# A change to a kernel

A Trainium2 kernel in raw Bass. Each change is traced through the code before it is run; then its result is given, and at the end why.

## The inputs

From the reference program:

~~~python
D_MODEL = 1024
BATCH = 1
SEQ = 128
DEPTH = 1
DEC_BATCH = 1
DEC_SEQ = 1024
PAST_LEN = 128
GRID_W = 64
CONV_WIDTH = D_MODEL // 2
MLSTM_HEADS = 4
MLSTM_DH = (D_MODEL // 2) // MLSTM_HEADS
MLSTM_W = MLSTM_HEADS * MLSTM_DH
MLSTM_CHUNK = 64
N_DIRS = 2
IN_COLS = 3 * CONV_WIDTH + 4 * MLSTM_W + 2 * N_DIRS * MLSTM_HEADS
PEER_HEADS = 8
PEER_DQ = 256
PEER_NKEYS = 128
PEER_N = PEER_NKEYS * PEER_NKEYS
PEER_TOPK = 16
PEER_BLOCK = 128
EPS = 1e-6
kernel_name = 'hymba_shortconv_bimlstm_peer_dit_step'
_drawn_inputs = setup_inputs
def setup_inputs(seed: int = 0) -> dict:
    key = jax.random.key(seed)
    ks = jax.random.split(key, 24)
    nrm = jax.random.normal
    D = D_MODEL
    f = jnp.float32
    return {
        'x_prompt': nrm(ks[0], (BATCH, SEQ, D), f),
        'x_sample': nrm(ks[1], (DEC_BATCH, DEC_SEQ, D), f),
        'state_C': 0.5 * nrm(ks[2], (DEC_BATCH, DEPTH, N_DIRS, MLSTM_HEADS, MLSTM_DH, MLSTM_DH), f),
        'state_n': 0.5 * nrm(ks[3], (DEC_BATCH, DEPTH, N_DIRS, MLSTM_HEADS, MLSTM_DH), f),
        'state_m': nrm(ks[4], (DEC_BATCH, DEPTH, N_DIRS, MLSTM_HEADS), f),
        'c': nrm(ks[5], (DEC_BATCH, D), f),
        'c_ctx': nrm(ks[6], (D,), f),
        'w_ada': 0.5 * D ** -0.5 * nrm(ks[7], (DEPTH, D, 6 * D), f),
        'b_ada': 0.01 * nrm(ks[8], (DEPTH, 6 * D), f),
        'g_norm1': 1.0 + 0.01 * nrm(ks[9], (DEPTH, D), f),
        'w_in': D ** -0.5 * nrm(ks[10], (DEPTH, D, IN_COLS), f),
        'b_igate': 0.1 * nrm(ks[11], (DEPTH, N_DIRS, MLSTM_HEADS), f),
        'b_fgate': 3.0 + 0.1 * nrm(ks[12], (DEPTH, N_DIRS, MLSTM_HEADS), f),
        'conv_w': 3.0 ** -0.5 * nrm(ks[13], (DEPTH, 3, CONV_WIDTH), f),
        'conv_b': 0.01 * nrm(ks[14], (DEPTH, CONV_WIDTH), f),
        'g_mlstm': 1.0 + 0.01 * nrm(ks[15], (DEPTH, MLSTM_HEADS, MLSTM_DH), f),
        'w_out': D ** -0.5 * nrm(ks[16], (DEPTH, D, D), f),
        'g_norm2': 1.0 + 0.01 * nrm(ks[17], (DEPTH, D), f),
        'peer_wq': D ** -0.5 * nrm(ks[18], (DEPTH, D, PEER_HEADS * PEER_DQ), f),
        'peer_k1': (PEER_DQ // 2) ** -0.5 * nrm(ks[19], (DEPTH, PEER_NKEYS, PEER_DQ // 2), f),
        'peer_k2': (PEER_DQ // 2) ** -0.5 * nrm(ks[20], (DEPTH, PEER_NKEYS, PEER_DQ // 2), f),
        'peer_u': D ** -0.5 * nrm(ks[21], (DEPTH, PEER_N, D), f),
        'peer_v': 0.3 * nrm(ks[22], (DEPTH, PEER_N, D), f),
        'g_final': 1.0 + 0.01 * nrm(ks[23], (D,), f),
    }
def setup_inputs(seed=0):
    import zlib
    import numpy as np
    out = dict(_drawn_inputs(seed))
    spreads = {}
    factors = {'state_C': 33.956,
     'state_n': 51.495,
     'state_m': 22.08,
     'g_norm1': 2.841,
     'conv_b': 44.738,
     'g_mlstm': 64.0,
     'g_norm2': 60.64,
     'g_final': 32.042}
    for name, (base, spread) in spreads.items():
        noise = np.random.default_rng([zlib.crc32(name.encode()), seed]).standard_normal(out[name].shape)
        drawn = base * np.exp(spread * noise) if base else spread * noise
        out[name] = __import__('jax').numpy.asarray(drawn.astype(out[name].dtype))
    for name, factor in factors.items():
        out[name] = (out[name] * factor).astype(out[name].dtype)
    return out
~~~

## The kernel

This version passes the check below. Parts that the changes do not touch are left out, as marked.

~~~python
from contextlib import ExitStack
import concourse.bass as bass
from concourse import mybir
ALU = mybir.AluOpType
ACT = mybir.ActivationFunctionType
F32 = mybir.dt.float32
U32 = mybir.dt.uint32
X = mybir.AxisListType.X
P = 128
D = 1024
KC = D // P
NT = 9
TOK = NT * P
BANK = 512
HEADS = 4
# ... lines 16 to 19 left out
KEYS = 128
EPS = 1e-6
LOW = -1.0e30
DROPPED = -3.0e38
KINDS = 7
CG, XG, BG, Q, K, V, OG = range(KINDS)
GATES = 4 * HEADS
THIRDS = 3
THIRD = TOK // THIRDS
NEG_U_PARTS = ((0, 0, P + BANK), (32, P + BANK, TOK))
DECAY_PARTS = ((64, 0, P + BANK), (96, P + BANK, TOK))
TIME_ROWS = (0, 32, 64, 96)
def carry_wait(nc, t, engine):
    spot = t["carry"]
    if engine == "act":
        nc.scalar.copy(spot[:, 0:1], t["ident"][:, 0:1])
    elif engine == "pool":
# ... lines 37 to 42 stand in the diff
    FULL, MODS = 2, 3
    ROWS = 3 * 32 + 2
    HALF = KC // 2
    with ExitStack() as own:
        def sb(name, shape):
            return own.enter_context(nc.sbuf_tensor(name, shape, F32))
        def psum(name, shape):
# ... lines 50 to 68 stand in the diff
        mod_out = sem("mod_out")
        def condition(i):
            return min(i, 1)
        def place(i, k):
            return hT[:, k, i * P:(i + 1) * P]
        with nc.Block() as block:
            @block.sync
            def _(sp):
                sp.dma_start(cond[:], t["cond"]).then_inc(cond_in, 16)
                def load_piece(j):
                    if j >= SLOTS:
                        sp.wait_ge(piece_used, j - SLOTS + 1)
                    sp.dma_start(wada[:, j % SLOTS], t["w_ada"][j]).then_inc(piece_in[j % SLOTS], 16)
                def load_x(i):
                    sp.dma_start(xt[:, i], t["x"][i]).then_inc(x_in[i], 16)
                load_piece(0)
                load_piece(1)
                sp.dma_start(g1[:], t["g_norm1"]).then_inc(g1_in, 16)
                load_x(0)
                sp.wait_ge(mod_zeroed, 1)
                b_rows = t["b_ada"].rearrange("(j q n) -> q j n", q=4, n=P)
                for q in range(4):
                    sp.dma_start(mod[32 * q:32 * q + 2], b_rows[q].partition_broadcast(2)).then_inc(bias_in, 16)
                load_piece(2)
                load_x(1)
                load_piece(3)
                for i in range(2, NT):
                    load_x(i)
                for tensor, name in zip(gates, ("w_gate", "b_gate", "m0")):
# ... lines 98 to 103 stand in the diff
                    sp.dma_start(mod_rows[q], mod[32 * q:32 * q + 2]).then_inc(mod_out, 16)
                sp.wait_ge(mod_out, 64)
            @block.gpsimd
            def _(pool):
                nc.gpsimd.memset(mod[:], 0.0).then_inc(mod_zeroed, 1)
                nc.gpsimd.memset(ident[:], 1.0)
                pool.drain()
                nc.gpsimd.affine_select(out=ident[:], in_=ident[:], compare_op=ALU.is_equal, fill=0.0,
                                        base=0, pattern=[[-1, P]], channel_multiplier=1).then_inc(started, 1)
            @block.scalar
            def _(act):
                act.wait_ge(cond_in, 16)
                nc.scalar.activation(silu[:], cond[:], ACT.Silu).then_inc(silu_done, 1)
                def root(i):
                    act.wait_ge(meansq, i + 1)
                    nc.scalar.activation(st[:, i, 2:3], st[:, i, 1:2], ACT.Sqrt).then_inc(rooted, 1)
                def evict_low(i):
                    act.wait_ge(turned, i + 1)
                    c = condition(i)
                    for k in range(HALF):
                        last = nc.scalar.activation(place(i, k), ps[i % FULL][:, k], ACT.Identity,
                                                    bias=shift[:, k, c:c + 1], scale=gain[:, k, c:c + 1])
                    last.then_inc(low_evicted, 1)
# ... lines 127 to 129 left out
                for i in range(NT):
                    evict_low(i)
                    if i + 3 < NT:
                        root(i + 3)
            @block.tensor
            def _(pe):
                def multiply(j):
                    pe.wait_ge(piece_in[j % SLOTS], 16 * (j // SLOTS) + 16)
                    if j >= MODS:
                        pe.wait_ge(biased, j - MODS + 1)
                    for k in range(KC):
                        for q in range(4):
                            last = nc.tensor.matmul(ps_mod[j % MODS][32 * q:32 * q + 2, 0:P], silu[:, k, :],
# ... lines 143 to 145 left out
                def turn(i):
                    pe.wait_ge(scaled, i + 1)
                    if i >= FULL:
                        pe.wait_ge(low_evicted, i - FULL + 1)
                        pe.wait_ge(high_evicted, i - FULL + 1)
                    for k in range(KC):
                        last = nc.tensor.matmul(ps[i % FULL][:, k], xt[:, i, k * P:(k + 1) * P], diag[:, i],
                                                start=True, stop=True)
                    last.then_inc(turned, 1)
                pe.wait_ge(ps_zeroed, MODS)
                pe.wait_ge(silu_done, 1)
                multiply(0)
                multiply(1)
                turn(0)
                multiply(2)
                turn(1)
                multiply(3)
                for j in range(FIRST):
                    pe.wait_ge(biased, j + 1)
                    last = nc.tensor.transpose(ps_col[:, j, 0:ROWS], mod[0:ROWS, j, :], ident[0:ROWS, 0:ROWS])
                last.then_inc(columns_done, 1)
# ... lines 167 to 174 stand in the diff
                    dve.wait_ge(piece_used, j + 1)
                    nc.vector.tensor_tensor(mod[0:ROWS, j, :], ps_mod[j % MODS][0:ROWS, 0:P], mod[0:ROWS, j, :],
                                            ALU.add).then_inc(biased, 1)
                def scale(i):
                    dve.wait_ge(x_in[i], 16)
                    nc.vector.tensor_tensor_reduce(out=square[:], in0=xt[:, i], in1=xt[:, i], scale=1.0,
                                                   scalar=0.0, op0=ALU.mult, op1=ALU.add, accum_out=st[:, i, 0:1])
                    dve.drain()
                    nc.vector.tensor_scalar(st[:, i, 1:2], st[:, i, 0:1], 1.0 / D, EPS, ALU.mult,
                                            ALU.add).then_inc(meansq, 1)
                    dve.wait_ge(rooted, i + 1)
                    nc.vector.reciprocal(st[:, i, 3:4], st[:, i, 2:3])
                    dve.drain()
                    nc.vector.tensor_scalar(diag[:, i], ident[:], st[:, i, 3:4], None,
                                            ALU.mult).then_inc(scaled, 1)
                def evict_high(i):
                    dve.wait_ge(turned, i + 1)
                    c = condition(i)
                    for k in range(HALF, KC):
                        last = nc.vector.tensor_scalar(place(i, k), ps[i % FULL][:, k], gain[:, k, c:c + 1],
                                                       shift[:, k, c:c + 1], ALU.mult, ALU.add)
                    last.then_inc(high_evicted, 1)
                for j in range(MODS):
                    nc.vector.memset(ps_mod[j][:, 0:P], 0.0).then_inc(ps_zeroed, 1)
# ... lines 199 to 202 left out
                scale(0)
                scale(1)
                bias(2)
                bias(3)
                scale(2)
                dve.wait_ge(g1_in, 16)
                dve.wait_ge(columns_done, 1)
                for j in range(2):
                    ks = slice(4 * j, 4 * j + 4)
                    column = ps_col[:, j, :].rearrange("p (q r) -> p q r", r=32)[:, :, 0:2]
                    nc.vector.tensor_copy(shift[:, ks], column)
                for j in range(2):
                    ks = slice(4 * j, 4 * j + 4)
                    column = ps_col[:, 2 + j, :].rearrange("p (q r) -> p q r", r=32)[:, :, 0:2]
                    nc.vector.scalar_tensor_tensor(out=gain[:, ks], in0=column, scalar=1.0,
                                                   in1=g1[:, ks].unsqueeze(2).to_broadcast([P, 4, 2]),
# ... lines 219 to 224 stand in the diff
                        scale(i + 3)
                    if i:
                        bias(i + 3)
def mod_vector(t, cond, v):
    return t["mod"][cond, v * D:(v + 1) * D].partition_broadcast(P)
def context_stage(nc, ctx, t, ident, hT, gates, s, room, cx, og0, cg0):
    W = DH + 1
    HD = HEADS * DH
    NL = NT - 1
    ORDER = (3, 2, 1, 0)
    wg, gb, m0 = gates
    w, qT, kT, vT = s["w"], s["qT"], s["kT"], s["vT"]
    times, cols, masks, select = s["times"], s["cols"], s["masks"], s["select"]
    conv, gm = s["conv"], s["gm"]
    h2 = s["ch2"]
    with ExitStack() as own:
        def sb(name, shape, dt=F32):
            return own.enter_context(nc.sbuf_tensor(name, shape, dt))
        def psum(name, shape):
            return own.enter_context(nc.psum_tensor(name, shape, F32))
        def sem(name):
            return ctx.enter_context(nc.semaphore(name))
# ... lines 247 to 255 left out
        chunks = lambda a: a.rearrange("h (c n) -> h c n", c=NT)
        chunks_of = lambda a: a.rearrange("h (c n) -> h c n", n=P)
        cp = room[:, 11 * TOK:11 * TOK + KINDS * HD].rearrange("p (i h n) -> p i h n", i=KINDS, h=HEADS)
        ktok, sT, hsum = (sb(n, [P, HEADS, P])[:] for n in ("ctx_ktok", "ctx_sT", "ctx_hsum"))
        vtok = sb("ctx_vtok", [P, HEADS, W])[:]
        seen = vT[:].rearrange("p (d h n) -> p d h n", d=2, h=HEADS)
        kw = kT[:].rearrange("p (d h n) -> p d h n", d=2, h=HEADS)
        h2T = sb("ctx_h2T", [P, KC, P])
        cat = h2T[:]
        new, tmp = sb("new", [P, 2, HEADS, W]), sb("ctx_tmp", [P, HEADS, P])
        ends, newm = sb("ends", [HEADS, 3, NT]), sb("newm", [HEADS, 2])
        den, st = sb("ctx_den", [P, 2, HEADS]), sb("ctx_st", [P, 4])
        qs, sc = sb("ctx_qs", [P, 2, 2, P]), sb("ctx_sc", [P, 2, KEYS])
        keys = sb("ctx_keys", [P, 2, KEYS])
        val, ind = sb("ctx_val", [P, 2, TOPK]), sb("ctx_ind", [P, 2, TOPK], U32)
        work = sb("ctx_work", [P, 2 * TOPK * TOPK])
        cand, cand2 = work[:, 0:TOPK * TOPK], work[:, TOPK * TOPK:]
        sc2 = work[:, TOPK * TOPK:].rearrange("p (s k) -> p s k", s=2)
        onehot = work[:].rearrange("p (k j) -> p k j", j=TOPK)
        best, pos = sb("ctx_best", [P, TOPK]), sb("ctx_pos", [P, TOPK], U32)
# ... lines 276 to 287 stand in the diff
            return four[:, b:b + 2, 0:2 * W].rearrange("p b (h n) -> p b h n", h=2)
# ... lines 289 to 296 stand in the diff
        sides_done, sides_taken = sem("c_sides_done"), sem("c_sides_taken")
        spread, argued, exped = sem("c_spread"), sem("c_argued"), sem("c_exped")
        weighted, ready = sem("c_weighted"), sem("c_ready")
        kv_done, kv_taken, num_done, num_taken = sem("c_kv_done"), sem("c_kv_taken"), sem("c_num_done"), sem("c_num_taken")
        h_meansq, h_rooted, h_ready, h_turned = sem("c_h_meansq"), sem("c_h_rooted"), sem("c_h_ready"), sem("c_h_turned")
        cat_ready, mixed, mix_read = sem("c_cat_ready"), sem("c_mixed"), sem("c_mix_read")
        meansq, rooted, normed, turned, h2T_ready = (sem(n) for n in ("c_meansq", "c_rooted", "c_normed", "c_turned",
                                                                     "c_h2T_ready"))
        wq_in, q_done, q_copied = t["piece_in"], sem("c_q_done"), sem("c_q_copied")
        WQ_BASE = 3 * 16
        s_done, s_copied, sc_read = sem("c_s_done"), sem("c_s_copied"), sem("c_sc_read")
        chosen, softened = sem("c_chosen"), sem("c_softened")
        first_done, first_taken = sem("c_first_done"), sem("c_first_taken")
        state_out = sem("c_state_out")
        late, late_in = t["late"], t["x_in"][0]
        with nc.Block() as block:
            @block.sync
            def _(sp):
                for n, h in enumerate(ORDER):
# ... lines 316 to 323 stand in the diff
                        sp.dma_start(h2[:], t["g_norm2"].partition_broadcast(P)).then_inc(vec_in, 16)
                sp.wait_ge(g_args, 2)
                sp.dma_start(t["new_m"], newm[:]).then_inc(state_out, 16)
                sp.wait_ge(g_turned, 1)
                for a in range(2):
                    sp.dma_start(wo[:, :, a * BANK:(a + 1) * BANK],
                                 t["w_out"][:, :, a * BANK:(a + 1) * BANK]).then_inc(wo_in, 16)
                for vector, v in ((gain, 4), (gate1, 2), (shift, 3)):
                    sp.dma_start(vector, mod_vector(t, 0, v)).then_inc(vec_in, 16)
                sp.dma_start(x1, t["x"][0]).then_inc(vec_in, 16)
                for d in range(2):
                    sp.wait_ge(kv_taken, d + 1)
                    sp.dma_start(t["new_C"][d].rearrange("h k v -> k h v"), new[:, d, :, 0:DH]).then_inc(state_out, 16)
                    for h in range(HEADS):
                        sp.dma_start(t["new_n"][d, h], new[:, d, h, DH:W]).then_inc(state_out, 16)
                sp.wait_ge(mixed, 1)
                for h in range(PH):
# ... lines 341 to 352 left out
            def _(pool):
# ... lines 354 to 359 left out
                nc.gpsimd.affine_select(out=masks[:, 0], in_=masks[:, 0], compare_op=ALU.is_ge, fill=0.0,
                                        base=0, pattern=[[1, P]], channel_multiplier=-1)
                nc.gpsimd.affine_select(out=masks[:, 1], in_=masks[:, 1], compare_op=ALU.is_ge, fill=0.0,
                                        base=0, pattern=[[-1, P]], channel_multiplier=1)
                for at in TIME_ROWS:
                    pool.drain()
                    nc.gpsimd.affine_select(out=select[at:at + HEADS], in_=select[at:at + HEADS],
                                            compare_op=ALU.is_equal, fill=0.0, base=0,
                                            pattern=[[-1, HEADS], [0, P]], channel_multiplier=1)
                pool.drain()
                nc.gpsimd.memset(t["junk"][:, 0:1], 1.0).then_inc(consts, 1)
                pool.wait_ge(state_out, 16 * 12)
                pool.wait_ge(chosen, 1)
                for k in range(cx["early"]):
                    nc.gpsimd.indirect_dma_start(
                        out=cx["ring"][k], out_offset=None, in_=t["uv_rows"],
                        in_offset=bass.IndirectOffsetOnAxis(ap=expert[:, 0, k:k + 1], axis=0),
# ... lines 377 to 390 stand in the diff
                        rows = slice(32 * j, 32 * j + GATES)
                        for kind in range(4):
                            first = 32 * j + HEADS * kind
                            last = nc.tensor.matmul(four[32 * kind:32 * kind + HEADS, j, 0:THIRD],
                                                    ident[rows, first:first + HEADS], raw[rows], start=True, stop=True)
                    last.then_inc(g_proj, 1)
# ... lines 397 to 409 stand in the diff
                    pe.wait_ge(head_taken, HEADS)
                    for b, kind in ((0, K), (1, V)):
                        for h in range(HEADS):
                            last = nc.tensor.transpose(heads(b)[:, h], cp[:, kind, h], ident[:])
                        last.then_inc(sides_done, 1)
                    for h in range(HEADS):
                        last = nc.tensor.matmul(heads(2)[:, h], cp[:, K, h], cp[:, Q, h], start=True, stop=True)
                    last.then_inc(sides_done, 1)
                def project_half(n, kind, half):
                    if n >= 2:
                        pe.wait_ge(first_taken, n - 1)
                    a, b = half * BANK, (half + 1) * BANK
                    for k in range(KC):
                        last = nc.tensor.matmul(pp[n % 2][:, a:b], w[:, kind, k, :], hT[:, k, P + a:P + b],
                                                start=(k == 0), stop=(k == KC - 1))
                    last.then_inc(first_done, 1)
                def project_first(n, kind):
                    for half in range(2):
                        project_half(n, kind, half)
# ... lines 429 to 445 left out
                for d in range(2):
                    for kind, src in enumerate((gmb, em)):
                        for c in range(NT):
                            at = ((d * 2 + kind) * NT + c) * HEADS
# ... lines 450 to 474 left out
                for a in range(2):
                    for k in range(KC):
                        last = nc.tensor.matmul(four[:, a], cat[:, k, :], wo[:, k, a * BANK:(a + 1) * BANK],
# ... lines 478 to 481 left out
                for k in range(KC):
                    last = nc.tensor.transpose(four[:, 2 + k // 4, (k % 4) * P:(k % 4 + 1) * P],
                                               h2[:, k * P:(k + 1) * P], ident[:])
                last.then_inc(turned, 1)
                def query(h):
# ... lines 487 to 489 left out
                    for half in range(2):
                        for k in range(KC):
                            last = nc.tensor.matmul(four[:, h % 2, half * P:(half + 1) * P],
# ... lines 493 to 495 left out
                def score(h):
# ... lines 497 to 499 left out
                    for half in range(2):
                        last = nc.tensor.matmul(four[:, 2 + h % 2, half * P:(half + 1) * P], qs[:, h % 2, half, :],
# ... lines 502 to 519 left out
            def _(act):
# ... lines 521 to 526 left out
                def take_head(n):
                    h = ORDER[n]
                    act.wait_ge(kind_used, (n + 1) * KINDS)
                    src = pp[n % 2][:, 0:KINDS * P].rearrange("p (i n) -> p i n", i=KINDS)
                    nc.scalar.copy(cp[:, 0:3, h, :], src[:, 0:3])
                    nc.scalar.activation(cp[:, Q, h, :], src[:, Q], ACT.Copy, scale=float(DH) ** -0.5)
                    nc.scalar.copy(cp[:, K:OG + 1, h, :], src[:, K:OG + 1]).then_inc(head_taken, 1)
# ... lines 534 to 549 left out
                by_kind = ps_cols[:, 0:16 * NT].rearrange("p (a b n) -> p a b n", a=2, b=2)
# ... lines 551 to 566 left out
                nc.scalar.copy(h2T[:], four[:, 2:4].rearrange("p b (k n) -> p (b k) n", n=P)).then_inc(h2T_ready, 1)
                def take_query(h):
# ... lines 569 to 571 left out
                    nc.scalar.copy(qs[:, h % 2], four[:, h % 2, 0:2 * P].rearrange("p (s n) -> p s n", s=2))\
                        .then_inc(q_copied, 1)
                def take_scores(h):
# ... lines 575 to 577 left out
                    nc.scalar.copy(sc[:], four[:, 2 + h % 2, 0:2 * P].rearrange("p (s n) -> p s n", s=2))\
# ... lines 579 to 584 left out
                for h in range(PH):
                    if h + 1 < PH:
                        take_query(h + 1)
                    take_scores(h)
                    if h == 0:
                        act.wait_ge(first_done, 2)
                        nc.scalar.copy(vT[:], pp[0][:]).then_inc(first_taken, 1)
                    if h == 4:
                        act.wait_ge(first_done, 4)
                        nc.scalar.copy(kT[:], pp[1][:]).then_inc(first_taken, 1)
                    if h == 6:
                        act.wait_ge(q_done, 5)
                        act.wait_ge(first_done, 6)
                        nc.scalar.activation(og0, pp[0][:], ACT.Sigmoid).then_inc(first_taken, 1)
                    if h:
                        soften(h - 1)
                act.wait_ge(first_done, 8)
                nc.scalar.copy(cg0, pp[1][:]).then_inc(first_taken, 1)
                soften(PH - 1)
                act.wait_ge(first_done, 10)
# ... lines 605 to 620 stand in the diff
                    last = nc.vector.tensor_scalar(out.rearrange("h (j n) -> h j n", j=THIRDS),
                                                   four[at:at + HEADS, 0:THIRDS, 0:THIRD], gb[at:at + HEADS, :], None,
                                                   ALU.add)
                    if n == 3:
                        dve.drain()
                        nc.vector.memset(t["carry"][:, 2:3], 0.0).then_inc(g_forget, 1)
                last.then_inc(gp_taken, 1)
                dve.wait_ge(g_log, 1)
                for d in range(2):
                    nc.vector.scalar_tensor_tensor(out=gf[d], in0=gf[d], scalar=0.0, in1=lg[d], op0=ALU.min,
                                                   op1=ALU.subtract)
                dve.drain()
                for d in range(2):
                    run = (lambda a: a) if d == 0 else (lambda a: a[:, ::-1])
                    end = P - 1 if d == 0 else 0
                    nc.vector.tensor_tensor_scan(out=run(bsum), data0=keep, data1=run(gf[d]), initial=0.0,
                                                 op0=ALU.mult, op1=ALU.add)
# ... lines 638 to 646 left out
                    first = 1 if d == 0 else NT - 1
# ... lines 648 to 651 left out
                    src = slice(1, NT - 1) if d == 0 else slice(NT - 1, 1, -1)
                    dst = slice(2, NT) if d == 0 else slice(NT - 2, 0, -1)
# ... lines 654 to 656 left out
                    before = ends[:, 2, :].unsqueeze(2).to_broadcast([HEADS, NT, P])
# ... lines 658 to 669 left out
                dve.wait_ge(head_taken, HEADS)
# ... lines 671 to 743 left out
                nc.vector.tensor_tensor(h2[:], four[:, 0:2].rearrange("p b n -> p (b n)"), gate1, ALU.mult)\
# ... lines 745 to 815 left out
BODY = ["ktok", "og", "vtok", "s", "u0", "a0", "cg", "kv0", "xg", "num0", "k", "a1", "u1", "bg", "kv1", "q",
        "num1", "v", "hT"]
# ... lines 818 to 834 left out
def mixer_stage(nc, ctx, t, ident, hT, s, cx, wo, gfin, wo_in):
    W = DH + 1
    NL = NT - 1
# ... lines 838 to 841 left out
    with ExitStack() as own:
        def sb(name, shape):
            return own.enter_context(nc.sbuf_tensor(name, shape, F32))
        def sem(name):
            return ctx.enter_context(nc.semaphore(name))
        w, qT, kT, vT = s["w"], s["qT"], s["kT"], s["vT"]
# ... lines 848 to 863 left out
        region = [cx["banks"][:, 3 * r * BANK:3 * (r + 1) * BANK] for r in range(2)]
        mix0 = region[1][:, 0:2 * BANK]
        cat0 = s["cat0"]
        cat0_ready, gfin_in = t["started"], t["x_in"][2]
        w_in = s["w_in"]
# ... lines 869 to 895 left out
        def wide_at(name, c):
            return reg(name)[:, (c // 3) * BANK + (c % 3) * W:(c // 3) * BANK + (c % 3 + 1) * W]
        with nc.Block() as block:
            @block.sync
            def _(sp):
                def load_w(h, name):
                    sp.dma_start(w[:, PROJ[name]], t["w_in"][h, PROJ[name]]).then_inc(w_in[PROJ[name]], 16)
# ... lines 903 to 911 left out
                for h in range(HEADS):
                    for name in BODY:
# ... lines 914 to 917 left out
                        if name == "bg" and h == HEADS - 1:
                            sp.wait_ge(jobs_done, job_done(h, "bg"))
                            for a in range(2):
                                sp.dma_start(wo[:, :, a * BANK:(a + 1) * BANK],
                                             t["w_out"][:, :, a * BANK:(a + 1) * BANK]).then_inc(wo_in[a], 16)
                            sp.dma_start(gfin, t["g_final"].partition_broadcast(P)).then_inc(gfin_in, 16)
                        if name in ("bg", "hT"):
                            store_mixed(h, int(name == "hT"), name)
# ... lines 926 to 957 left out
            def _(pe):
                def project(name, head, free_at):
                    pe.wait_ge(w_in[PROJ[name]], 16 * (HEADS + head))
                    pe.wait_ge(free[free_at[0]], free_at[1])
                    for k in range(KC):
                        for a, b in ((0, BANK), (BANK, NL * P)):
                            last = nc.tensor.matmul(reg(name)[:, a:b], w[:, PROJ[name], k, :], hT[:, k, P + a:P + b],
                                                    start=(k == 0), stop=(k == KC - 1))
                    last.then_inc(jobs_done, 1)
                def mix_first(a, ks):
                    for k in ks:
                        nc.tensor.matmul(mix0[:, a * BANK:(a + 1) * BANK], cat0[:, k, :],
                                         wo[:, k, a * BANK:(a + 1) * BANK], start=(k == 0),
                                         stop=(k == 2 * HEADS - 1))
                def body(h):
# ... lines 973 to 985 left out
                    turn("ktok", kT)
# ... lines 987 to 991 left out
                    for c in range(NL):
                        last = nc.tensor.matmul(tiles("s")[:, c], kT[:, c * P:(c + 1) * P], qT[:, c * P:(c + 1) * P],
# ... lines 994 to 1042 left out
                    take("hT")
                    for c in range(NL):
                        last = nc.tensor.transpose(tiles("hT")[:, c], hsum[:, c, :], ident[:])
# ... lines 1046 to 1057 left out
            def _(act):
                EVICT = {"q": (qT, float(DH) ** -0.5), "k": (kT, 1.0), "v": (vT, 1.0)}
# ... lines 1060 to 1125 left out
            def _(dve):
# ... lines 1127 to 1159 left out
                def body(h):
                    def weights(d):
# ... lines 1162 to 1168 left out
                        nc.vector.tensor_tensor(qa, qa, by_tile(qT[:]), ALU.mult)
# ... lines 1170 to 1239 left out
                    dve.wait_ge(jobs_done, job_done(h, "hT"))
                    last = nc.vector.scalar_tensor_tensor(out=cat0[:, HEADS + h, :], in0=toks("hT")[:, 0:P],
# ... lines 1242 to 1246 left out
                    nc.vector.scalar_tensor_tensor(out=mixed_rows(h, 1), in0=toks("hT"), scalar=gm[:, h:h + 1],
                                                   in1=og, op0=ALU.mult, op1=ALU.mult)\
                        .then_inc(free[region_of("hT")], 1)
                for h in range(HEADS):
                    body(h)
def peer_stage(nc, ctx, t, ident, room, cx, wo, gfin, wo_in):
    NL = NT - 1
# ... lines 1254 to 1264 left out
    with ExitStack() as own:
        def sb(name, shape, dt=F32):
            return own.enter_context(nc.sbuf_tensor(name, shape, dt))
        def psum(name, shape):
            return own.enter_context(nc.psum_tensor(name, shape, F32))
        def sem(name):
            return ctx.enter_context(nc.semaphore(name))
# ... lines 1272 to 1299 left out
        banks = cx["banks"]
        acc = [banks[:, 0:2 * BANK], cx["acc"]]
        ps_q, ps_s = (banks[:, b * BANK:b * BANK + 2 * P].rearrange("p (s n) -> p s n", s=2) for b in (2, 5))
        mix = banks[:, 3 * BANK:5 * BANK]
# ... lines 1304 to 1318 left out
        with nc.Block() as block:
            @block.sync
            def _(sp):
# ... lines 1322 to 1343 left out
                sp.wait_ge(y_out, 16 * NT)
# ... lines 1345 to 1370 left out
            def _(pe):
# ... lines 1372 to 1387 left out
                def mix_quarter(n, quarter):
# ... lines 1389 to 1392 left out
                    for k in range(part * KC // 2, (part + 1) * KC // 2):
                        last = nc.tensor.matmul(mix[:, a * BANK:(a + 1) * BANK], cat[:, k, :],
                                                wo[:, k, a * BANK:(a + 1) * BANK], start=(k == 0),
# ... lines 1396 to 1409 left out
                for i in range(NL):
                    for h in range(PH):
# ... lines 1412 to 1416 left out
                        for k in range(UNIT):
# ... lines 1418 to 1420 left out
                            for a in range(2):
                                last = nc.tensor.matmul(acc[i % 2][:, a * BANK:(a + 1) * BANK], diag[:, k % DIAG, :],
                                                        uv[:, k % RING, D + a * BANK:D + (a + 1) * BANK],
# ... lines 1424 to 1647 left out
                                if g == MODULATE_AFTER:
                                    modulate(i + 1, gain[:], shift[:])
                finish_sums(NL)
                finish_squares(NL)
                finish_norm(NL)
def build(nc, t):
    with ExitStack() as ctx:
        def sb(name, shape):
            return ctx.enter_context(nc.sbuf_tensor(name, shape, F32))
        ident = sb("ident", [P, P])
        t["junk"], t["tock"], t["carry"] = sb("junk", [P, 8]), sb("tock", [P, 2]), sb("carry", [P, 3])
        t["ident"] = ident
        started = t["started"] = ctx.enter_context(nc.semaphore("started"))
        place = sb("hT_then_w_out", [P, KC * TOK])
        hT = place[:].rearrange("p (k n) -> p k n", k=KC)
        wo = place[:, 0:KC * D].rearrange("p (k n) -> p k n", k=KC)
# ... lines 1664 to 1669 stand in the diff
            def shared(name, shape, dt=F32):
                return early.enter_context(nc.sbuf_tensor(name, shape, dt))
            room = shared("room", [P, 16 * D])[:]
            rows = room.rearrange("p (r n) -> p r n", n=D)
            cx = {"ring": [rows[:, r] for r in (8, 9, 13, 14, 4, 5, 6, 7)], "slots": 8, "early": 4, "spare": [rows[:, r] for r in (0, 1, 2, 3, 10, 11, 12)],
                 "v_expert": rows[:, 15, 0:P].bitcast(U32),
# ... lines 1676 to 1687 stand in the diff
                                    ("cex", [P, PH, TOPK]), ("cz", [P, PH])):
                    s[name] = both.enter_context(nc.sbuf_tensor(name, shape, F32))
# ... lines 1690 to 1695 stand in the diff
            peer_stage(nc, ctx, t, ident, room, cx, wo, gfin, wo_in)
def layouts(i):
    import numpy as np
    a = {k: np.asarray(v) for k, v in i.items()}
    w_in = a["w_in"][0]
    def spread(g):
        wide = np.zeros(g.shape[:-1] + (32,), g.dtype)
        wide[..., :HEADS] = g
        return wide.reshape(g.shape[:-2] + (P,))
    out = {
        "x": np.concatenate([a["x_prompt"].reshape(1, P, D), a["x_sample"].reshape(NT - 1, P, D)]),
        "cond": np.stack([a["c_ctx"], a["c"][0]]).reshape(2, KC, P).transpose(2, 1, 0),
        "w_ada": a["w_ada"][0].reshape(KC, P, 12, 512).transpose(2, 1, 0, 3),
        "b_ada": a["b_ada"][0],
        "g_norm1": a["g_norm1"][0].reshape(KC, P).T, "g_norm2": a["g_norm2"][0], "g_final": a["g_final"],
        "w_in": w_in[:, :3584].reshape(KC, P, KINDS, HEADS, P)[:, :, [1, 2, 0, 3, 4, 5, 6]].transpose(3, 2, 1, 0, 4),
        "w_gate": w_in[:, 3584:].reshape(KC, P, GATES).transpose(1, 0, 2),
# ... lines 1713 to 1723 left out
OUTS = {"y": (NT, P, D), "new_C": (2, HEADS, DH, DH), "new_n": (2, HEADS, DH, 1), "new_m": (HEADS, 2)}
SCRATCH = {"mod": (2, 6 * D), "cat": (NT - 1, P, 2 * HEADS, P), "x1c": (P, D)}
def kernel(**inputs):
# ... lines 1727 to 1730 left out
    t = {k: nc.dram_tensor(f"in_{k}", a.shape, F32, kind="ExternalInput").ap() for k, a in arrays.items()}
    t.update({k: nc.dram_tensor(f"out_{k}", s, F32, kind="ExternalOutput").ap() for k, s in OUTS.items()})
# ... lines 1733 to 1737 left out
    return (y[0].reshape(1, P, D), y[1:].reshape(1, (NT - 1) * P, D),
            r["out_new_C"].reshape(1, 1, 2, HEADS, DH, DH), r["out_new_n"].reshape(1, 1, 2, HEADS, DH),
            r["out_new_m"].T.reshape(1, 1, 2, HEADS))
~~~

## The check

Each version is built for the chip and then run in the instruction-level simulator with its race detector on. The run must end, and the outputs must be finite and agree with the reference within bounds. A version can fail by a data race, a semaphore race, a deadlock, NaN or inf, wrong values, a read of memory that it has not written, or a refusal by the build. The simulator fills memory that was never written with NaN and refuses most reads of bytes that still belong to an earlier tile.

## Change 1, to the kernel above

~~~diff
--- before.py
+++ after.py
@@ -37,6 +37,11 @@
         return nc.gpsimd.tensor_tensor(spot[:, 1:2], t["ident"][:, 0:1], t["ident"][:, 0:1], ALU.add)
     else:
         nc.vector.memset(spot[:, 2:3], 0.0)
+EARLY_KINDS = 3
+def conv_weights(t):
+    return t["w_place"][:].rearrange("p (i k n) -> p i k n", i=KINDS, k=KC)
+def gate_sum_rows(bank):
+    return bank[:, 0:THIRD]
 def modulation_stage(nc, ctx, t, ident, hT, room, gates, g_in, started):
     PIECES, SLOTS = 12, 4
     FIRST = 2 * D // BANK
@@ -50,19 +55,23 @@
             return own.enter_context(nc.psum_tensor(name, shape, F32))
         def sem(name):
             return ctx.enter_context(nc.semaphore(name))
+        w = conv_weights(t)
         wada = room.rearrange("p (s k n) -> p s k n", s=SLOTS, k=KC)
         cond, silu = sb("cond", [P, KC, 2]), sb("silu", [P, KC, 2])
         mod = sb("mod", [P, PIECES, P])
         xt, square, st = sb("xt", [P, NT, D]), sb("square", [P, D]), sb("st", [P, NT, 4])
         g1, gain, shift = sb("g1", [P, KC]), sb("gain", [P, KC, 2]), sb("shift", [P, KC, 2])
         diag = sb("rstd_diag", [P, NT, P])
-        ps_mod, ps_col = [psum(f"ps_mod{j}", [P, BANK]) for j in range(MODS)], psum("ps_col", [P, FIRST, P])
-        ps = [psum(f"psn{j}", [P, KC, P]) for j in range(FULL)]
+        banks = t["head_banks"]
+        ps_mod = [banks[:, j * BANK:(j + 1) * BANK] for j in range(MODS)]
+        ps_col = banks[:, MODS * BANK:(MODS + 1) * BANK].rearrange("p (j n) -> p j n", j=FIRST)
+        ps = [banks[:, (4 + 2 * j) * BANK:(6 + 2 * j) * BANK].rearrange("p (k n) -> p k n", k=KC) for j in range(FULL)]
         cond_in, bias_in, g1_in = sem("cond_in"), sem("bias_in"), sem("g1_in")
         piece_in = t["piece_in"] = [sem(f"piece_in{j}") for j in range(SLOTS)]
         x_in = t["x_in"] = [sem(f"x_in{i}") for i in range(NT)]
         mod_zeroed, ps_zeroed, silu_done = sem("mod_zeroed"), sem("ps_zeroed"), sem("silu_done")
-        t["ps_zeroed"] = ps_zeroed
+        gate_sums = gate_sum_rows(banks[:, MODS * BANK:(MODS + 1) * BANK])
+        first_kinds = banks[:, 4 * BANK:6 * BANK]
         piece_used, biased, columns_done = sem("piece_used"), sem("biased"), sem("columns_done")
         gain_ready, meansq, rooted, scaled = sem("gain_ready"), sem("meansq"), sem("rooted"), sem("scaled")
         turned, low_evicted, high_evicted = sem("turned"), sem("low_evicted"), sem("high_evicted")
@@ -98,6 +107,8 @@
                     sp.dma_start(tensor[:], t[name]).then_inc(g_in, 16)
                 for j in range(FIRST, PIECES):
                     load_piece(j)
+                for kind in range(KINDS):
+                    sp.dma_start(w[:, kind], t["w_in"][HEADS - 1, kind]).then_inc(t["w_loaded"][kind], 16)
                 sp.wait_ge(biased, PIECES)
                 mod_rows = t["mod"].rearrange("c (j q n) -> q c j n", q=4, n=P)
                 for q in range(4):
@@ -167,8 +178,24 @@
                 for i in range(FULL, NT):
                     turn(i)
                     multiply(i + FIRST - FULL)
+                pe.wait_ge(g_in, 48)
+                pe.wait_ge(ps_zeroed, MODS + 1)
+                pe.wait_ge(low_evicted, NT)
+                pe.wait_ge(high_evicted, NT)
+                for k in range(KC):
+                    for j in range(THIRDS):
+                        last = nc.tensor.matmul(gate_sums[32 * j:32 * j + GATES], gates[0][:, k, :],
+                                                hT[:, k, j * THIRD:(j + 1) * THIRD], start=(k == 0),
+                                                stop=(k == KC - 1))
+                last.then_inc(t["g_raw"], 1)
                 for j in range(NT + FIRST - FULL, PIECES):
                     multiply(j)
+                for kind in range(EARLY_KINDS):
+                    pe.wait_ge(t["w_loaded"][kind], 16)
+                    for k in range(KC):
+                        last = nc.tensor.matmul(first_kinds[:, kind * P:(kind + 1) * P], w[:, kind, k, :],
+                                                hT[:, k, 0:P], start=(k == 0), stop=(k == KC - 1))
+                    last.then_inc(t["kind_used"], 1)
             @block.vector
             def _(dve):
                 def bias(j):
@@ -219,6 +246,7 @@
                                                    op0=ALU.add, op1=ALU.mult)
                 dve.drain()
                 nc.vector.memset(t["carry"][:, 2:3], 0.0).then_inc(gain_ready, 1)
+                nc.vector.memset(gate_sums, 0.0).then_inc(ps_zeroed, 1)
                 for i in range(NT):
                     evict_high(i)
                     if i + 3 < NT:
@@ -276,12 +304,13 @@
         where, picked = sb("ctx_where", [P, 2, TOPK], U32), sb("ctx_picked", [P, 2, TOPK])
         iota, neg_best = sb("ctx_iota", [P, TOPK]), sb("ctx_neg_best", [P, 1])
         ex, z, expert = s["cex"], s["cz"], s["cexpert"]
-        four = psum("ctx_four", [P, 4, BANK])
-        gate_sums = four[:, 3, 0:THIRD]
+        banks = t["head_banks"]
+        four = banks[:, 0:4 * BANK].rearrange("p (b n) -> p b n", b=4)
+        gate_sums = gate_sum_rows(four[:, 3])
         raw = tmp[:].rearrange("p h n -> p (h n)")[:, 0:THIRD]
         RAW_ROWS = 32 * (THIRDS - 1) + GATES
         ps_cols = four[:, 3]
-        pp = [psum(f"ctx_pp{j}", [P, 2 * BANK]) for j in range(2)]
+        pp = [banks[:, (4 + 2 * j) * BANK:(6 + 2 * j) * BANK] for j in range(2)]
         def heads(b):
             return four[:, b].rearrange("p (h n) -> p h n", h=HEADS)
         def wide(b):
@@ -289,8 +318,8 @@
         def pairs(a):
             return a.rearrange("p (b h) n -> p b h n", b=2)
         w_in = s["w_in"]
-        kind_used, head_taken = sem("c_kind_used"), sem("c_head_taken")
-        g_raw, g_kept, sums_zeroed = sem("g_raw"), sem("g_kept"), t["ps_zeroed"]
+        kind_used, head_taken = t["kind_used"], sem("c_head_taken")
+        g_raw, g_kept = t["g_raw"], sem("g_kept")
         g_proj, g_forget, g_log, g_args = sem("g_proj"), sem("g_forget"), sem("g_log"), sem("g_args")
         g_exp, g_turned, cols_ready, gp_taken = sem("g_exp"), sem("g_turned"), sem("cols_ready"), sem("gp_taken")
         consts, small_in, wo_in, vec_in = sem("c_consts"), sem("c_small_in"), sem("c_wo_in"), sem("c_vec_in")
@@ -316,8 +345,9 @@
                     for kind in range(KINDS):
                         if n:
                             sp.wait_ge(kind_used, (n - 1) * KINDS + kind + 1)
-                        sp.dma_start(w[:, kind], t["w_in"][h, kind]).then_inc(w_in[kind], 16)
-                    if n == 0:
+                            sp.dma_start(w[:, kind], t["w_in"][h, kind]).then_inc(w_in[kind], 16)
+                        if (n, kind) != (1, EARLY_KINDS - 1):
+                            continue
                         sp.dma_start(conv[:], t["conv"]).then_inc(small_in, 16)
                         sp.dma_start(gm[:], t["g_mlstm"]).then_inc(small_in, 16)
                         sp.dma_start(keys[:], t["keys"]).then_inc(small_in, 16)
@@ -377,14 +407,6 @@
                     ).then_inc(cx["rows_in"][k], 16)
             @block.tensor
             def _(pe):
-                pe.wait_ge(t["g_in"], 48)
-                pe.wait_ge(sums_zeroed, 3 + 1)
-                for k in range(KC):
-                    for j in range(THIRDS):
-                        last = nc.tensor.matmul(gate_sums[32 * j:32 * j + GATES], wg[:, k, :],
-                                                hT[:, k, j * THIRD:(j + 1) * THIRD], start=(k == 0),
-                                                stop=(k == KC - 1))
-                last.then_inc(g_raw, 1)
                 def spread_gates():
                     pe.wait_ge(g_kept, 1)
                     for j in range(THIRDS):
@@ -397,13 +419,13 @@
                 for n in range(HEADS):
                     if n >= 2:
                         pe.wait_ge(head_taken, n - 1)
-                    for kind in range(KINDS):
+                    for kind in range(0 if n else EARLY_KINDS, KINDS):
                         pe.wait_ge(w_in[kind], 16 * n + 16)
                         for k in range(KC):
                             last = nc.tensor.matmul(pp[n % 2][:, kind * P:(kind + 1) * P], w[:, kind, k, :],
                                                     hT[:, k, 0:P], start=(k == 0), stop=(k == KC - 1))
                         last.then_inc(kind_used, 1)
-                        if (n, kind) == (0, 0):
+                        if (n, kind) == (0, EARLY_KINDS):
                             spread_gates()
                 def sides():
                     pe.wait_ge(gp_taken, 1)
@@ -605,16 +627,14 @@
                 nc.scalar.activation(qT[:], pp[0][:], ACT.Copy, scale=float(DH) ** -0.5).then_inc(first_taken, 1)
             @block.vector
             def _(dve):
-                nc.vector.memset(gate_sums, 0.0).then_inc(sums_zeroed, 1)
+                dve.wait_ge(g_raw, 1)
+                nc.vector.tensor_copy(raw[0:RAW_ROWS], gate_sums[0:RAW_ROWS]).then_inc(g_kept, 1)
                 nc.vector.memset(keep, 1.0)
                 nc.vector.memset(low, 0.0)
                 nc.vector.memset(ends[:], 0.0)
                 dve.drain()
                 nc.vector.memset(chunks(keep)[:, :, 0:1], 0.0)
                 nc.vector.memset(chunks(low)[:, :, 0:1], LOW)
-                dve.wait_ge(t["g_in"], 48)
-                dve.wait_ge(g_raw, 1)
-                nc.vector.tensor_copy(raw[0:RAW_ROWS], gate_sums[0:RAW_ROWS]).then_inc(g_kept, 1)
                 dve.wait_ge(g_proj, 1)
                 for n, out in ((2, gf[0]), (3, gf[1]), (0, gi[0]), (1, gi[1])):
                     at = 32 * n
@@ -1664,6 +1684,9 @@
         gfin = place[:, KC * D:(KC + 1) * D]
         wo_in = [ctx.enter_context(nc.semaphore(f"wo_in{a}")) for a in range(2)]
         NL = NT - 1
+        t["w_loaded"] = [ctx.enter_context(nc.semaphore(f"w_in{k}")) for k in range(KINDS)]
+        t["kind_used"] = ctx.enter_context(nc.semaphore("c_kind_used"))
+        t["g_raw"] = ctx.enter_context(nc.semaphore("g_raw"))
         t["late"] = {name: sb(f"late_{name}", [P, D]) for name in ("gate1", "gain", "shift", "next_x")}
         t["g_in"] = ctx.enter_context(nc.semaphore("g_in"))
         with ExitStack() as early:
@@ -1676,12 +1699,14 @@
                  "wt": rows[:, 15, P:2 * P],
                  "rows_in": [ctx.enter_context(nc.semaphore(f"c_rows_in{j}")) for j in range(8)],
                  "read": ctx.enter_context(nc.semaphore("c_read"))}
-            with ExitStack() as both:
+            with ExitStack() as both, ExitStack() as head:
+                t["head_banks"] = head.enter_context(nc.psum_tensor("head_banks", [P, 8 * BANK], F32))[:]
                 gates = [both.enter_context(nc.sbuf_tensor(name, shape, F32))
                          for name, shape in (("wg", [P, KC, GATES]), ("gb", [P, 1]), ("m0", [HEADS, 2]))]
+                t["w_place"] = both.enter_context(nc.sbuf_tensor("w", [P, KINDS * KC * P], F32))
                 modulation_stage(nc, ctx, t, ident, hT, room, gates, t["g_in"], started)
-                s = {"w_in": [ctx.enter_context(nc.semaphore(f"w_in{k}")) for k in range(KINDS)]}
-                for name, shape in (("w", [P, KINDS, KC, P]), ("qT", [P, NL * P]), ("kT", [P, NL * P]),
+                s = {"w_in": t["w_loaded"], "w": conv_weights(t)}
+                for name, shape in (("qT", [P, NL * P]), ("kT", [P, NL * P]),
                                     ("vT", [P, NL * P]), ("times", [P, 2, P + BANK]),
                                     ("cols", [P, 2, 2, NT, HEADS]), ("masks", [P, 2, P]), ("select", [P, HEADS, P]),
                                     ("conv", [P, HEADS, 4]), ("gm", [P, HEADS]), ("ch2", [P, D]),
@@ -1690,6 +1715,7 @@
                 s["cat0"] = both.enter_context(nc.sbuf_tensor("cat0", [P, KC, P], F32))
                 s["cexpert"] = both.enter_context(nc.sbuf_tensor("cexpert", [P, 2, PH * TOPK], U32))
                 context_stage(nc, ctx, t, ident, hT, gates, s, room, cx, *cx["spare"][0:2])
+                head.close()
                 cx["acc"] = early.enter_context(nc.psum_tensor("acc", [P, D], F32))
                 cx["banks"] = early.enter_context(nc.psum_tensor("banks", [P, 6 * BANK], F32))[:]
                 mixer_stage(nc, ctx, t, ident, hT, s, cx, wo, gfin, wo_in)
~~~

### Trace

1. Hunks in diff order.
- Helpers: `EARLY_KINDS = 3`, `conv_weights(t)`, `gate_sum_rows(bank)`.
- Modulation declarations: `ps_mod`, `ps_col` and `ps` become views of `t["head_banks"]` (banks 0-2, 3, 4-5 and 6-7). `w`, `gate_sums` (bank 3) and `first_kinds` (banks 4-5) are added.
- Modulation SP: seven loads of `w[:, kind]` on `w_loaded[kind]`.
- Modulation PE: gate sums go before `multiply(11)`, and kinds 0-2 go after it.
- Modulation DVE: a fourth `ps_zeroed` increment on a memset of `gate_sums`.
- Context declarations: `four` is banks 0-3, `pp` is banks 4-7, and `kind_used` and `g_raw` come from `t`.
- Context SP: loads for n=0 are dropped, and small loads are issued at (1, 2).
- Context PE: gate sums removed, the n=0 loop starts at kind 3, and `spread_gates` runs at (0, 3).
- Context DVE: the memset and the `g_in` wait are removed, and the `raw` copy goes first.
- Build: three semaphore groups, `head_banks`, `w` allocated early, `head.close()`.

2. Views. `banks` is [P, 4096] fp32, 16 KiB per partition, exactly the eight banks. `ps_mod[j]` is one bank each. `ps_col` is 512 columns seen as 4 x 128. `ps[0]` is columns 2048-3071, banks 4-5, and `ps[1]` is banks 6-7. Context `four[:, 3]` is bank 3, the same place as modulation's `gate_sums`: both give columns 1536 to 1919. `pp[0]` is `banks[:, 4*BANK:6*BANK]`, which equals `first_kinds`. The results carried between the stages therefore sit where the next stage reads them. Could something else claim these banks between the blocks? `head` stays open until after `context_stage`, and neither stage's printed lines now allocate PSUM. After `head.close()`, `acc` (2 banks) and `banks` (6) fill the eight.

3. SBUF during modulation, in bytes per partition. Outer: `ident` 512, `junk`/`tock`/`carry` 52, `place` 36864, `late` 16384, `room` 65536, gates 524, `w` 28672, together 148544. Own: `cond` and `silu` 128, `mod` 6144, `xt` 36864, `square` 4096, `st` 144, `g1`/`gain`/`shift` 160, `diag` 4608, together 52144. The total is 200688 against about 208 KiB = 212992, leaving about 12 KiB. Context only moves `w` earlier in the order; its sum is unchanged.

4. The memset of `gate_sums` in bank 3. Do the transposes into `ps_col`, or the reads of it, still run? DVE passes `dve.wait_ge(columns_done, 1)`, reads all four column groups, then executes `dve.drain()` and the `gain_ready` memset, and only then writes bank 3. PE touches bank 3 again only after `pe.wait_ge(ps_zeroed, MODS + 1)`, the value 4. Between these, PE works in banks 0-2 (`multiply`) and 4-7 (`turn`), so no two engines share bank 3. The earlier wait `ps_zeroed` 3 is met only by the three `ps_mod` memsets, since the fourth follows them on the same engine and depends on `columns_done`.

5. Gate-sum matmuls. Output rows are 0-15, 32-47 and 64-79 for j = 0, 1, 2, with 384 columns inside bank 3. Three groups are open at once in one bank, each starting at k=0. The Trainium skill's PSUM page states that the flag clears bits per bank x 32-partition quadrant, so the three groups in quadrants 0, 1 and 2 do not clear each other. Rows 16-31 and 48-63 are read by the `raw` copy of 80 rows; the memset wrote all 128 partitions.

6. Is hT complete for that read? `low_evicted` and `high_evicted` rise once per tile, on the last of four writes, and PE waits for 9 of each. The skill says that ScalarE and VectorE queues are strict FIFO, and the increment on the fourth write closes tile 8; the passing `take_head` publishes three `cp` writes by one final increment in the same way. `gates[0]` is covered by `g_in` 48, three loads of 16.

7. Can the new waits deadlock? PE before them has issued `turn(8)` and `multiply(10)`. DVE runs `evict_high(i)`, `scale(i+3)`, `bias(i+3)`.
- At i=1, `bias(4)` needs `piece_used` 5, from `multiply(4)`, which follows `turn(2)`. `turn(2)` needs `scaled` 3, from `scale(2)` before the loop, and `high_evicted` 1, from i=0.
- At i=4, `bias(7)` needs `multiply(7)`, after `turn(5)`; `turn(5)` needs `scaled` 6, from `scale(5)` at i=2, and `high_evicted` 4, from i=3. These are issued earlier on DVE.
- At i=7, `bias(10)` needs `multiply(10)`, which is before the new wait.
- At i=8, `evict_high(8)` needs `turned` 9, issued. Then `high_evicted` is 9. `bias(11)` comes after it on DVE and needs `multiply(11)`, which follows the gate sums.
No cycle. The leftover range is `range(9+4-2, 12)`, just 11, and `multiply(11)` needs `biased` 9, from i=5. ACT's evictions need `turned`, and its roots need `meansq`.

8. SP in modulation. `load_piece(11)` needs `piece_used` 8, from `multiply(7)`. The seven `w` loads then follow without waits, into memory nobody used before, and SP waits `biased` 12 afterwards. PE's kinds 0-2 wait on those loads, while `bias(11)` needs only `multiply(11)`, which precedes them. No cycle. The source is head `HEADS - 1` = 3 = `ORDER[0]`, so the weights match n=0.

9. Kinds 0-2 into bank 4, columns 0-383. Bank 4 last held tile 8 (8 % 2 = 0, `ps[0]`), read by ACT in its low half; PE already waited for both eviction counts at 9. The three groups are sequential in disjoint columns, so each start clears bits but leaves the finished data. Kind 3 later takes columns 384-511, and kinds 4-6 take bank 5.

10. `kind_used` count: 3 in modulation, then 4 in context gives 7, which `take_head(0)` awaits. SP at n=1, kind k waits k+1: values 1, 2 and 3 are already met, so `w[:, 0:3]` is reloaded after its readers finished. Kind 3 waits 4, from PE's (0, 3). PE at n=0 waits `w_in[kind]` 16; the second load of kinds 3-6 is issued only after that kind's matmuls, so one increment source can meet the wait. At n=1 it waits 32. The total per kind is 1 + 3 = 4 loads, and the mixer's `16 * (HEADS + head)` starts at 64 as before, one more load making `16*4` + its own count unchanged.

11. Correction to step 10: `16 * (HEADS + head)` for head 0 is 64, the fourth load itself or the mixer's arrangement in lines left out. What matters is that four increments of 16 are made before the mixer, as before the change; that holds.

12. Small loads. At n=0 every pass hits `continue`; at (1, 2) they are issued once, after waits for at most 3, which are already met. Their order on `small_in` and `vec_in` relative to later loads stays. A consumer waiting for them cannot block SP from reaching them.

13. `spread_gates` at (0, 3) waits `g_kept`; DVE's first action is `dve.wait_ge(g_raw, 1)`, already raised in modulation, then the copy. No cycle. Does removing the DVE wait on `g_in` expose `gb` or `m0`? PE waited `g_in` 48 before the matmuls that raise `g_raw`, so `g_raw` carries the ordering to DVE. The `raw` copy reads bank 3 while PE writes kind 3 into bank 4 for n=0; bank 5 and banks 0-2 come only after `g_kept`.

14. Operand types. `w` is now an access pattern rather than a tensor handle; printed uses `w[:, kind, k, :]` and `w[:, PROJ[name]]` index it the same way. `pp[0][:]` and `four[at:at+HEADS, 0:THIRDS, 0:THIRD]` also index views with equal shapes. Uses in lines left out cannot be checked.

15. Weighing. No printed line leads to a fault. The riskiest new access is the gate-sum accumulation in `ps_col`'s old bank while DVE and ACT still work; it is closed by `pe.wait_ge(ps_zeroed, MODS + 1)` with the `columns_done` wait before the memset, and by the two waits for `NT` evictions. The carried bank 4 results rest on the same eviction waits and on `head_banks` staying open. The forecast is a pass, with the remaining doubt in lines left out.

Verdict before the run: it passes the check (chance of passing: 88 in 100).

### Result

The version passed the check. It also gave the right result on a Trainium2 chip.

## Why change 1 passed

A near version read memory that it had not written, or went out of bounds:

~~~text
RuntimeError: Attempt to read data for psum tensor ctx_four (id: 7) accessed memory that's potentially conflicting with
  - ps_col (line 55, 
~~~

From that version to this one:

~~~diff
--- before.py
+++ after.py
@@ -63,12 +63,14 @@
         g1, gain, shift = sb("g1", [P, KC]), sb("gain", [P, KC, 2]), sb("shift", [P, KC, 2])
         diag = sb("rstd_diag", [P, NT, P])
-        ps_mod, ps_col = [psum(f"ps_mod{j}", [P, BANK]) for j in range(MODS)], psum("ps_col", [P, FIRST, P])
-        ps = [psum(f"psn{j}", [P, KC, P]) for j in range(FULL)]
+        banks = t["head_banks"]
+        ps_mod = [banks[:, j * BANK:(j + 1) * BANK] for j in range(MODS)]
+        ps_col = banks[:, MODS * BANK:(MODS + 1) * BANK].rearrange("p (j n) -> p j n", j=FIRST)
+        ps = [banks[:, (4 + 2 * j) * BANK:(6 + 2 * j) * BANK].rearrange("p (k n) -> p k n", k=KC) for j in range(FULL)]
         cond_in, bias_in, g1_in = sem("cond_in"), sem("bias_in"), sem("g1_in")
         piece_in = t["piece_in"] = [sem(f"piece_in{j}") for j in range(SLOTS)]
         x_in = t["x_in"] = [sem(f"x_in{i}") for i in range(NT)]
         mod_zeroed, ps_zeroed, silu_done = sem("mod_zeroed"), sem("ps_zeroed"), sem("silu_done")
-        gate_sums = gate_sum_rows(ps_col[:].rearrange("p j n -> p (j n)"))
-        first_kinds = ps[0][:].rearrange("p k n -> p (k n)")
+        gate_sums = gate_sum_rows(banks[:, MODS * BANK:(MODS + 1) * BANK])
+        first_kinds = banks[:, 4 * BANK:6 * BANK]
         piece_used, biased, columns_done = sem("piece_used"), sem("biased"), sem("columns_done")
         gain_ready, meansq, rooted, scaled = sem("gain_ready"), sem("meansq"), sem("rooted"), sem("scaled")
@@ -303,10 +305,11 @@
         iota, neg_best = sb("ctx_iota", [P, TOPK]), sb("ctx_neg_best", [P, 1])
         ex, z, expert = s["cex"], s["cz"], s["cexpert"]
-        four = psum("ctx_four", [P, 4, BANK])
+        banks = t["head_banks"]
+        four = banks[:, 0:4 * BANK].rearrange("p (b n) -> p b n", b=4)
         gate_sums = gate_sum_rows(four[:, 3])
         raw = tmp[:].rearrange("p h n -> p (h n)")[:, 0:THIRD]
         RAW_ROWS = 32 * (THIRDS - 1) + GATES
         ps_cols = four[:, 3]
-        pp = [psum(f"ctx_pp{j}", [P, 2 * BANK]) for j in range(2)]
+        pp = [banks[:, (4 + 2 * j) * BANK:(6 + 2 * j) * BANK] for j in range(2)]
         def heads(b):
             return four[:, b].rearrange("p (h n) -> p h n", h=HEADS)
@@ -1697,5 +1700,6 @@
                  "rows_in": [ctx.enter_context(nc.semaphore(f"c_rows_in{j}")) for j in range(8)],
                  "read": ctx.enter_context(nc.semaphore("c_read"))}
-            with ExitStack() as both:
+            with ExitStack() as both, ExitStack() as head:
+                t["head_banks"] = head.enter_context(nc.psum_tensor("head_banks", [P, 8 * BANK], F32))[:]
                 gates = [both.enter_context(nc.sbuf_tensor(name, shape, F32))
                          for name, shape in (("wg", [P, KC, GATES]), ("gb", [P, 1]), ("m0", [HEADS, 2]))]
@@ -1712,4 +1716,5 @@
                 s["cexpert"] = both.enter_context(nc.sbuf_tensor("cexpert", [P, 2, PH * TOPK], U32))
                 context_stage(nc, ctx, t, ident, hT, gates, s, room, cx, *cx["spare"][0:2])
+                head.close()
                 cx["acc"] = early.enter_context(nc.psum_tensor("acc", [P, D], F32))
                 cx["banks"] = early.enter_context(nc.psum_tensor("banks", [P, 6 * BANK], F32))[:]
~~~

The change carries two results that are not yet read across the block boundary: the gate sums in bank 3 and head 3's kinds 0 to 2 in bank 4. The first context read is `nc.vector.tensor_copy(raw[0:RAW_ROWS], gate_sums[0:RAW_ROWS])`. It passes because both stages view one tensor, `head_banks`: `ps_col` and `four[:, 3]` both start at column 3 * 512 = 1536, and `first_kinds` and `pp[0]` both cover columns 2048 to 3071. The tensor stays allocated until `head.close()`, before `acc` and `banks` take the eight banks.

The near version wrote through `ps_col[:]` and read through a new `psum("ctx_four", [P, 4, BANK])`. The message names a read of `ctx_four` and a conflict with `ps_col`, which fits that copy: bytes last written under one tensor, read under another. The deciding rule comes from the check's text, which refuses a read of bytes that still belong to an earlier tile. `first_kinds` in `ps[0]`, read through `ctx_pp0`, is likely the same fault, but it was never reached. Whether the near version would work on a chip was not run.

Bank 3 is reused safely inside modulation: its memset follows `dve.wait_ge(columns_done, 1)`, the column reads and a drain, and the matmuls wait for `ps_zeroed` at `MODS + 1` = 4. Both eviction counts at 9 guard hT and bank 4.

The trace in hindsight. The forecast was right. Step 2 decided it: it matched both carried regions to one allocation that stays open; steps 4, 6 and 9 closed the reuse. Step 10 is false in "one more load making `16*4` + its own count": the mixer's wait for head 0 is 16 * (4 + 0) = 64, met by the four loads issued before the mixer (one in modulation, three in the context stage) with no further one. Step 11 half corrects it and leaves the source of the 64 open. `ORDER` ends in head 0, so the fourth load already holds that head's weights. The byte total of 200688 recounts correctly. Step 14 rested on left-out uses of `w`; the pass settles that doubt, and the chip result was right too.

To carry over. When a change leaves a PSUM result for a later stage to read, check that writer and reader reach it through the same allocation and that it stays open in between; reading the result at an equal bank position under a new tensor name is refused by this simulator.
